# A change to a kernel

A Trainium2 kernel in raw Bass. Each change is traced through the code before it is run; then its result is given, and at the end why.

## The inputs

From the reference program:

~~~python
D_MODEL = 1024
BATCH = 1
SEQ = 256
DEPTH = 4
MEM_LEN = 256
N_MIXERS = 3
MIX_W = 3 * D_MODEL // 4
XATTN_HEADS = 4
XATTN_W = D_MODEL - MIX_W
XATTN_HD = XATTN_W // XATTN_HEADS
DA_HD = 64
DA_HEADS = MIX_W // (2 * DA_HD)
Q_BLOCK = 128
N_BUCKETS = 32
MAX_DISTANCE = 128
HG_DK = 128
HG_HEADS = MIX_W // HG_DK
HG_DV = MIX_W // HG_HEADS
HG_CHUNK = 64
CONV_W = 3
D_FF = ((8 * D_MODEL // 3 + 255) // 256) * 256
LN_EPS = 1e-5
ALPHA = (2 * DEPTH) ** 0.25
BETA = (8 * DEPTH) ** -0.25
N_ATTN = (DEPTH + 2) // 3
N_HGRN = (DEPTH + 1) // 3
N_CONV = DEPTH // 3
ATTN_IN = 3 * MIX_W + XATTN_W
HGRN_IN = 5 * MIX_W + XATTN_W
CONV_IN = 3 * MIX_W + XATTN_W
kernel_name = 'hybrid_diffattn_hgrn2_shortconv_encoder'
_drawn_inputs = setup_inputs
def setup_inputs(seed: int = 0) -> dict:
    key = jax.random.key(seed)
    ks = jax.random.split(key, 18)
    def nrm(k, shape, scale):
        return jax.random.normal(k, shape, jnp.float32) * scale
    return {
        'x': nrm(ks[0], (BATCH, SEQ, D_MODEL), 1.0),
        'mem': nrm(ks[1], (BATCH, MEM_LEN, D_MODEL), 1.0),
        'rel_bias': nrm(ks[2], (N_BUCKETS, DA_HEADS), 0.5),
        'attn_w_in': nrm(ks[3], (N_ATTN, D_MODEL, ATTN_IN), D_MODEL ** -0.5),
        'attn_lambda': nrm(ks[4], (N_ATTN, 4, DA_HD), 0.1),
        'attn_subln': 1.0 + nrm(ks[5], (N_ATTN, 2 * DA_HD), 0.02),
        'hgrn_w_in': nrm(ks[6], (N_HGRN, D_MODEL, HGRN_IN), D_MODEL ** -0.5),
        'hgrn_lower_bound': 1.0 + nrm(ks[7], (DEPTH, 2, MIX_W), 0.1),
        'hgrn_norm': 1.0 + nrm(ks[8], (N_HGRN, MIX_W), 0.02),
        'conv_w_in': nrm(ks[9], (N_CONV, D_MODEL, CONV_IN), D_MODEL ** -0.5),
        'conv_w': nrm(ks[10], (N_CONV, CONV_W, MIX_W), CONV_W ** -0.5),
        'mem_w_kv': nrm(ks[11], (DEPTH, D_MODEL, 2 * XATTN_W), D_MODEL ** -0.5),
        'w_o': nrm(ks[12], (DEPTH, D_MODEL, D_MODEL), BETA * D_MODEL ** -0.5),
        'ln_gain': 1.0 + nrm(ks[13], (DEPTH, 2, D_MODEL), 0.02),
        'ln_bias': nrm(ks[14], (DEPTH, 2, D_MODEL), 0.02),
        'ffn_w_up': nrm(ks[15], (DEPTH, D_MODEL, 2 * D_FF), D_MODEL ** -0.5),
        'ffn_conv': nrm(ks[16], (DEPTH, CONV_W, 2 * D_FF), CONV_W ** -0.5),
        'ffn_w_down': nrm(ks[17], (DEPTH, D_FF, D_MODEL), BETA * D_FF ** -0.5),
    }
def setup_inputs(seed=0):
    import zlib
    import numpy as np
    out = dict(_drawn_inputs(seed))
    spreads = {}
    factors = {'attn_subln': 8.0, 'hgrn_lower_bound': 8.0, 'hgrn_norm': 25.421}
    for name, (base, spread) in spreads.items():
        noise = np.random.default_rng([zlib.crc32(name.encode()), seed]).standard_normal(out[name].shape)
        drawn = base * np.exp(spread * noise) if base else spread * noise
        out[name] = __import__('jax').numpy.asarray(drawn.astype(out[name].dtype))
    for name, factor in factors.items():
        out[name] = (out[name] * factor).astype(out[name].dtype)
    return out
~~~

## The kernel

This version passes the check below. Parts that the changes do not touch are left out, as marked.

~~~python
import math
from contextlib import ExitStack
import numpy as np
import concourse.bass as bass
from concourse import mybir
P = 128
SEQ = 256
D = 1024
KT = D // P
TT = SEQ // P
DEPTH = 4
MIX = 768
HEADS = MIX // P
PAIRS = HEADS // 2
XH = 4
XHD = 64
XW = XH * XHD
HD = 64
NB = 32
MAXD = 128
DFF = 2816
GROUPS = DFF // (2 * P)
UPT = 2 * DFF // P
EPS = 1e-5
ALPHA = (2 * DEPTH) ** 0.25
UNIT = 8 * P
WARM_UP = 2
WARM_NORM = 6
RAW, SPLIT, AHEAD = 5, 5, 4
LEVELS = 8
ALU = mybir.AluOpType
ACT = mybir.ActivationFunctionType
# ... lines 33 to 35 left out
AX = mybir.AxisListType.X
def layer_kind(layer):
    return ("attn", "hgrn", "conv")[layer % 3]
def make_schedule():
    chunks, items = [], []
    rounded = set()
    def round_early(u):
        rounded.add(u)
        items.append(("hi", u))
    def split_units(u):
        items.extend([("lo", u)] if u in rounded else [("hi", u), ("lo", u)])
    late = []
    LATER = {"UA": "taps", "UB": "taps"}
    def chunk(form, role, layer, index, between=(), after=(), held=False, late_unit=False):
# ... lines 50 to 75 left out
    for layer in range(DEPTH):
        kind = layer_kind(layer)
        it = lambda name, *a: (name, layer, *a)
# ... lines 79 to 83 left out
        if kind == "attn":
            order = [("F", "QK", h) for h in range(HEADS)] + [("T", "V", 0), ("T2", "V", 1), ("T2", "V", 2)]
            at = {0: [it("xlog", 0), it("xlog", 1)], 1: [it("xexp", 0)],
                  2: [it("xexp", 1), it("xprob", 0), it("xswap", 0), it("xfetch", 0)],
                  3: [it("xprob", 1), it("xswap", 1), it("xfetch", 1)],
                  5: [it("log", 0), it("log", 1)], 6: [it("exp", 0)], 7: [it("exp", 1)],
                  8: [it("prob", 0), it("swap", 0)],
                  9: [it("prob", 1), it("swap", 1), it("fetch", 0), it("fetch", 1), it("log", 2), it("log", 3)],
                  10: [it("exp", 2)], 11: [it("exp", 3), it("prob", 2), it("swap", 2), it("fetch", 2), it("xpv", 0), it("xpv", 1)],
                  12: [it("prob", 3), it("swap", 3), it("fetch", 3), it("spread", 0)],
                  13: [it("spread", 1), it("log", 4), it("log", 5)],
                  14: [it("pv", 0), it("pv", 1), it("ms", 0), it("exp", 4)],
                  15: [it("tok", 0), ("seed", 2 * layer, 1), it("exp", 5), it("prob", 4)],
                  16: [it("spread", 2)], 17: [it("scale", 0), it("prob", 5), it("spread", 3)],
                  18: [it("pv", 2), it("pv", 3), it("turnw", 4)], 19: [it("turnw", 5), it("ms", 1), it("tok", 1)],
                  20: [it("pv", 4), it("pv", 5), it("scale", 1)], 21: [it("ms", 2), it("tok", 2)], 22: [it("scale", 2)]}
            at[14].append(("seed", 2 * layer, 0))
            if layer == 0:
                order[1:1] = [("F", "KM", 0), ("T", "VM", 0)]
                at = {h + 4: row for h, row in at.items()}
                at[5].append(("prepare",))
# ... lines 105 to 182 left out
def trunk_kernel(nc, stream, x, x_t, mem_t, rel_bias, ln, lam, subln, lower, hnorm, cconv, fconv,
# ... lines 184 to 192 left out
    role_ord, seen = {}, {}
    for c, (form, role, layer, index) in enumerate(chunks):
        role_ord[c] = seen.get(role, 0)
        seen[role] = role_ord[c] + 1
    sig_ord = {c: n for n, c in enumerate(c for c, ch in enumerate(chunks) if ch[1] in ("FF", "FB", "HQ", "HG"))}
    value_ord = {}
    for c, (form, role, layer, index) in enumerate(chunks):
# ... lines 200 to 202 left out
    ordinal, seen = {}, {}
    for pos, item in enumerate(items):
        ordinal[pos] = seen.get(item[0], 0)
        seen[item[0]] = ordinal[pos] + 1
# ... lines 207 to 213 left out
    logit_name = [i[0] for i in items if i[0] in ("xlog", "log")]
    head_logit = [n for n, name in enumerate(logit_name) if name == "log"]
    exp_ord = {pos: n for n, pos in enumerate(p for p, i in enumerate(items) if i[0] in ("xexp", "exp"))}
    logits_of = {item[1]: logit_ord[pos] + 1 for pos, item in enumerate(items) if pos in logit_ord}
    prob_pos = [pos for pos, i in enumerate(items) if i[0] in ("xprob", "prob")]
    prob_ord = {(items[pos][0][:-4],) + items[pos][1:]: n for n, pos in enumerate(prob_pos)}
    swap_count, swap_ord, turned_ord, seen = {}, {}, {}, {}
    for item in items:
        if item[0] in ("xswap", "swap"):
            n = prob_ord[("x" if item[0][0] == "x" else "",) + item[1:]]
            swap_count[n] = seen[n % 2] = seen.get(n % 2, 0) + 1
            swap_ord[n] = len(swap_ord) + 1
        elif item[0] == "turnw":
            n = prob_ord["", item[1], item[2]]
            turned_ord[n] = len(turned_ord) + 1
    def weights_of(item):
        return prob_ord[("x" if item[0][0] == "x" else "",) + item[1:]]
    EARLY_TURNS = {(m, 1) for m in range(2 * DEPTH - 1)}
    turn_ord = {}
    for item in items:
        if item[0] == "turn":
# ... lines 235 to 240 left out
    for pos, item in enumerate(items):
# ... lines 242 to 247 left out
            banks = ()
        elif name in ("turn", "xturn"):
            banks = (0, 1)
        elif (name == "early" and item[2] == 0 or name == "half" and item[2] == 0 and item[1] not in early) and (
                chunks[item[1]][1] in ("UA", "UB") or item[1] in xq_wide | qk_wide):
            banks = (proj_ord[item[1]] % 2,)
        elif name in ("turnw", "bias_rows"):
            banks = (0,)
        elif name == "scale" and layer_kind(item[1]) == "attn":
            banks = (item[2] % 2,)
        elif name == "pv" and item[2] == 4:
            banks = (0,)
        elif name == "hpv" and item[2] + 1 < PAIRS:
# ... lines 261 to 265 left out
        elif name in ("scale", "hpv") or (name == "pv" and item[2] % 2 == 0):
# ... lines 267 to 278 left out
    with ExitStack() as ctx:
        def sb(name, shape, dt=F32):
            return ctx.enter_context(nc.sbuf_tensor(name, shape, dt))
        def sem(name):
            return ctx.enter_context(nc.semaphore(name))
        PAIR = [ctx.enter_context(nc.psum_tensor(f"pair{b}", [P, 2, 512], F32)) for b in range(2)]
        PROJ, SIDE = [t[:, 0, :] for t in PAIR], [t[:, 1, :] for t in PAIR]
        ACC_PAIR = [ctx.enter_context(nc.psum_tensor(f"acc{b}", [P, 2, 512], F32)) for b in range(2)]
        ACC = [t[:, i, :] for t in ACC_PAIR for i in range(2)]
# ... lines 288 to 304 left out
        with ExitStack() as place:
            def here(name, shape, dt=F32):
                return place.enter_context(nc.sbuf_tensor(name, shape, dt))
            prob = here("prob", [P, 2, 2, 2, SEQ])
            xprobT = here("xprobT", [P, 4 * SEQ])
        with ExitStack() as place:
            gate = here("gate", [P, PAIRS, 512])
            OD = here("od", [P, PAIRS, 2, 2, P])
# ... lines 313 to 339 left out
        QD, KE, TOT = [[t[:, d] for d in range(2)] for t in (qd, ke, tot)]
        q0 = sb("q0", [P, HEADS, SEQ])
        ksum = sb("ksum", [P, HEADS, SEQ])
        DG = sb("dg", [P, PAIRS, 2, 2, P])
# ... lines 344 to 346 left out
        ident = sb("ident", [P, P])
# ... lines 348 to 373 left out
        def level_keys(p):
            return ex[:].rearrange("p a b c s -> p (a b c s)")[:, p * 512:(p + 1) * 512]
        def crossed(of, lower, start, count, b):
            other = HEADS * SEQ
            return bass.AP(tensor=of, offset=lower * other + start,
                           ap=[[2 * other, P], [2 * b, count // (2 * b)], [b + (1 - 2 * lower) * other, 2], [1, b]])
        def block_parts(of, p, b, upper, count):
            other = HEADS * SEQ
            return bass.AP(tensor=of, offset=2 * p * SEQ + upper * b,
                           ap=[[2 * other, P], [other + (1 - 2 * upper) * b, 2], [2 * b, SEQ // b],
                               [1 if count else 0, b]])
        def head_out(layer, p):
            return QD[0][:, 2 * p:2 * p + 2, :].rearrange("p h s -> p (h s)") if layer == 1 else a_out[:, p, :]
        def head_sq(layer, p):
            return QD[1][:, 2 * p:2 * p + 2, :].rearrange("p h s -> p (h s)") if layer == 1 else a_sq[:, p, :]
        raw_landed = [sem(f"raw_landed{i}") for i in range(RAW)]
        hi_ready, lo_ready, unit_done = sem("hi_ready"), sem("lo_ready"), sem("unit_done")
        first_hi, first_lo = sem("first_hi"), sem("first_lo")
        acc_done, seeded = sem("acc_done"), sem("seeded")
        x_landed = sem("x_landed")
        xT_landed = [sem(f"xT_landed{q}") for q in range(4)]
        first_landed = [sem(f"first_landed{u}") for u in range(4)]
        cut_hi, cut_lo = [{"x": sem(f"x_{name}"), "mem": sem(f"mem_{name}")} for name in ("hi", "lo")]
        mem_landed, ident_landed = [sem("mem_landed0"), sem("mem_landed1")], sem("ident_landed")
# ... lines 398 to 402 left out
        rows_done, rows_ready = sem("rows_done"), sem("rows_ready")
        xq_lower, qk_lower = sem("xq_lower"), sem("qk_lower")
        xq_ready, km_ready, vm_ready = sem("xq_ready"), sem("km_ready"), sem("vm_ready")
        qk_ready, v_ready, value_done = sem("qk_ready"), sem("v_ready"), sem("value_done")
        logits_done, max_ready, exp_ready = sem("logits_done"), sem("max_ready"), sem("exp_ready")
        xprob_ready, xprob_turned, xprobT_ready, swapped = sem("xprob_ready"), sem("xprob_turned"), sem("xprobT_ready"), sem("swapped")
        prob_ready, prob_turned, probT_ready = sem("prob_ready"), sem("prob_turned"), sem("probT_ready")
        head_landed = sem("head_landed")
        swap_stored = [sem(f"swap_stored{s}") for s in range(2)]
        swap_landed = [sem(f"swap_landed{s}") for s in range(2)]
        pv_done, xpv_done, sq_ready = sem("pv_done"), sem("xpv_done"), sem("sq_ready")
        ms_eps_ready, ms_r_ready, tok_ready = sem("ms_eps_ready"), sem("ms_r_ready"), sem("tok_ready")
        scale_done, scale_hi, scale_read, mix_ready, xmix_ready = sem("scale_done"), sem("scale_hi"), sem("scale_read"), sem("mix_ready"), sem("xmix_ready")
# ... lines 416 to 425 left out
        scratch = nc.dram_tensor("bias_scratch", [HEADS, 512], F32, kind="Internal").ap()
        swap_scratch = [nc.dram_tensor(f"swap_scratch{n}", [4, 4, 32, 256 if items[pos][0] == "xprob" else 128], F32, kind="Internal").ap()
# ... lines 428 to 434 left out
        SMALL = 16 * (len(small) - 4 + 1)
        def first_of(layer, roles):
            return next(c for c, ch in enumerate(chunks) if ch[2] == layer and ch[1] in roles)
        load_gains = {}
        for layer in range(DEPTH):
            load_gains[first_of(layer, ("XQ",)) + 8] = 2 * layer
            load_gains[first_of(layer, ("UA",)) + 8] = 2 * layer + 1
        def act_of(form, role, layer, index):
            if role in ("KM", "VM"):
                return [lambda k, s: memT_hi[:, k, s], lambda k, s: memT_lo[:, k, s]]
            if role == "WO":
                return [lambda k, s: mixT_hi[:, 2 * index[1] + k, s], lambda k, s: mixT_lo[:, 2 * index[1] + k, s]]
            if role == "DN":
                g = index[1] % 2
                return [lambda k, s: gT_hi[:, g, k, s], lambda k, s: gT_lo[:, g, k, s]]
            return [lambda k, s: xT_hi[:, k, s], lambda k, s: xT_lo[:, k, s]]
        def norms_before(layer, role):
            return 2 * layer + (1 if role in ("UA", "UB") else 0)
        def proj_read(n):
            c = proj_chunk[n]
            form, role, layer, index = chunks[c]
            u = role_ord[c]
            return {"XQ": lambda: (xq_ready, u + 1), "KM": lambda: (km_ready, u + 1), "VM": lambda: (vm_ready, u + 1),
                    "QK": lambda: (qk_ready, u + 1), "V": lambda: (v_ready, value_ord[layer, index] + 1),
                    "HV": lambda: (v_ready, value_ord[layer, index] + 1),
                    "UA": lambda: (hid_ready, 2 * u + 1), "UB": lambda: (hid_ready, 2 * u + 2),
                    "FF": lambda: (sig_ready, sig_ord[c] + 1), "FB": lambda: (sig_ready, sig_ord[c] + 1),
                    "HQ": lambda: (sig_used, sig_ord[c] + 1), "HG": lambda: (sig_used, sig_ord[c] + 1),
                    "CG": lambda: (prod_ready, u + 1), "CB": lambda: (gb_read, u + 1)}[role]()
        def values_of(layer, p):
            return value_ord[layer, 0 if p == 0 else 2] + 1
        def logits_read(n):
            return (exp_ready if logit_name[n] == "xlog" else max_ready), n + 1
        def side_read(b, n):
# ... lines 469 to 477 left out
            if name == "scale":
                return (mix_ready, PAIRS * item[1] + item[2] + 1) if layer_kind(item[1]) == "attn" else (scale_read, item[2] + 1)
            if name == "level":
                return (off_ready, item[2] + 1) if item[3] == LEVELS else (level_read[item[2]], item[3] + 1)
            if name in ("pv", "hpv"):
                return sq_ready, pair_ord[item[1], item[2] if name == "hpv" else item[2] // 2] + 1
            if name == "turnw":
                return probT_ready, turned_ord[prob_ord["", item[1], item[2]]]
            return {"bias_rows": rows_ready, "xpv": xmix_ready}[name], u + 1
        def scale_hi_count(layer, p):
            return sum(1 for i in items if i[0] == "scale" and layer_kind(i[1]) == "attn" and i[1:] <= (layer, p))
        def x_count(m, t, h):
            return 2 * (TT * m + t) + h + 1
        def ex_free(n):
            if n in swap_count:
                return swap_stored[n % 2], 64 * swap_count[n]
            return xprob_ready, items[prob_pos[n]][2] + 1
        def swap_source(n):
            s = n % 2
            return (ex[:, s] if items[prob_pos[n]][0] == "xprob" else prob[:, s, 1:2]).rearrange("p i t s -> p (i t s)")
        def swap_target(n):
            name, layer, h = items[prob_pos[n]]
            if name == "prob":
                place = a_sq[:, 1 + h % 2]
            elif h:
                place = xprobT[:]
            elif layer_kind(layer) == "attn":
                place = probT[:, 4:6].rearrange("p h t k s -> p (h t k s)")
            else:
                place = prob[:, 0].rearrange("p i t s -> p (i t s)")
            return place.rearrange("p (a e) -> p a e", a=4)
        def side_bank(pos, k=0):
            return SIDE[side_ord[pos, k][0]]
        def turn_bank(pos, b):
            return ACC[b] if items[pos][1:3] in EARLY_TURNS else side_bank(pos, b)
        def quarter(of, q):
            at = q % 2 * 512
            return of[:, q // 2, at:at + 512].rearrange("p (k s) -> p k s", k=2)
        def turn_parts(item):
            return range(2) if len(item) == 3 else item[3:]
        block = ctx.enter_context(nc.Block())
        @block.sync
        def _(sp):
            def load_unit(u):
                sp.dma_start(raw[:, u % RAW, :], stream[u // 2, :, (u % 2) * UNIT:(u % 2 + 1) * UNIT]).then_inc(
                    raw_landed[u % RAW], 16)
# ... lines 524 to 534 left out
            def load_bias():
                sp.dma_start(bias[:], bass.AP(tensor=scratch.tensor, offset=1,
                                              ap=[[1, P], [512, HEADS], [1, 384]])).then_inc(bias_landed, 16)
            def next_unit(u):
# ... lines 539 to 562 left out
                if u == RAW + 6:
                    sp.wait_ge(rows_ready, 1)
                    sp.dma_start(scratch, bias_rows[:]).then_inc(rows_out, 16)
                if u == RAW + 8:
                    sp.wait_ge(rows_out, 16)
# ... lines 568 to 571 left out
            for item in items:
# ... lines 573 to 577 left out
                elif name in ("xswap", "swap"):
                    n = weights_of(item)
                    sp.wait_ge(swapped, swap_ord[n])
                    for a in range(4):
                        rows = slice(32 * a, 32 * a + 32)
                        sp.dma_start(swap_scratch[n][a].rearrange("b i e -> i b e"), swap_source(n)[rows].rearrange(
                            "i (b e) -> i b e", b=4)).then_inc(swap_stored[n % 2], 16)
                elif name in ("xfetch", "fetch"):
                    n = weights_of(item)
                    if swap_count[n] > 1:
                        sp.wait_ge(swap_landed[n % 2], 16 * (swap_count[n] - 1))
                    if name == "fetch" and item[2] >= 2:
                        sp.wait_ge(head_landed, 4 * (item[1] // 3) + item[2] - 1)
                    if name == "xfetch" and item[2] and item[1]:
                        sp.wait_ge(xpv_done, 2 * item[1])
                    sp.wait_ge(swap_stored[n % 2], 64 * swap_count[n])
                    sp.dma_start(swap_target(n), swap_scratch[n].rearrange("a b i e -> (b i) a e")).then_inc(swap_landed[n % 2], 16)
            for t in range(TT):
                for h in range(2):
                    at = slice(h * 512, (h + 1) * 512)
                    sp.wait_ge(x_ready, x_count(2 * DEPTH - 1, t, h))
                    sp.dma_start(out_dram[:, t, at], x_tok[:, t, at]).then_inc(out_landed, 16)
            sp.wait_ge(out_landed, 16 * 2 * TT)
        @block.tensor
        def _(pe):
            def side(pos, k=0):
                b, n = side_ord[pos, k]
                if n:
                    pe.wait_ge(*side_read(b, n - 1))
                return SIDE[b]
            def logits_banks(pos):
                n = logit_ord[pos]
                if n >= 2:
                    pe.wait_ge(*logits_read(n - 2))
                return ACC[2 * (n % 2)], ACC[2 * (n % 2) + 1]
            HI, LO = [(w_hi, xT_hi), (w_hi, xT_lo)], [(w_lo, xT_hi)]
# ... lines 614 to 752 left out
                    def add(c, ks, t, h):
                        b_hi, b_lo = act_of(*chunks[c])
                        n, tok, dst, at = chunks[c][3][0], slice(t * P, (t + 1) * P), ACC[2 * t + h][:], slice(h * 512, h * 512 + 512)
                        for k in ks:
                            slot = (2 * c + k) % SPLIT
                            end = n == chunks_of_sum - 1 and k == 1
                            pe.matmul(dst, b_hi(k, tok), w_hi[:, slot, at], start=False, stop=False, skip_group_check=True)
                            pe.matmul(dst, b_hi(k, tok), w_lo[:, slot, at], start=False, stop=False, skip_group_check=True)
                            last = pe.matmul(dst, b_lo(k, tok), w_hi[:, slot, at], start=False, stop=end, skip_group_check=True)
                        return last
# ... lines 763 to 783 left out
            def idle_work(count):
                for _ in range(count):
                    pe.matmul(ACC[0][:], zeros[:, 0:P], zeros[:], start=True, stop=True)
# ... lines 787 to 789 left out
            for pos, item in enumerate(items):
# ... lines 791 to 843 left out
                elif name == "xturn":
                    n = prob_ord["x", item[1], item[2]]
                    pe.wait_ge(xprob_ready, ordinal[pos] + 1)
                    for i in range(2):
                        bank = side(pos, i)
                        for k in range(2):
                            for t in range(TT):
                                last = pe.transpose(bank[:, k * SEQ + t * P:k * SEQ + (t + 1) * P],
                                                    prob[:, n % 2, i, t, k * P:(k + 1) * P], ident[:])
                        last.then_inc(xprob_turned, 1)
                elif name == "turnw":
                    layer, h = item[1:]
                    n = prob_ord["", layer, h]
                    if ordinal[pos] == 0:
                        pe.wait_ge(ident_landed, 16)
                    pe.wait_ge(prob_ready, ordinal[pos] + 1)
                    bank = side(pos)
                    for k in range(2):
                        for t in range(TT):
                            last = pe.transpose(bank[:, k * SEQ + t * P:k * SEQ + (t + 1) * P],
                                                prob[:, n % 2, 0, t, k * P:(k + 1) * P], ident[:])
                    last.then_inc(prob_turned, 1)
                elif name == "xpv":
                    layer, pr = item[1:]
                    u = ordinal[pos]
                    n = weights_of(item)
                    if n in swap_count:
                        pe.wait_ge(swap_landed[n % 2], 16 * swap_count[n])
                        weights = swap_target(n).rearrange("p a (i t k j) -> p i k t a j", i=2, t=2, k=2)
                    else:
# ... lines 874 to 877 left out
                    for k in range(2):
                        for i in range(2):
                            last = pe.matmul(bank[64 * i:64 * i + 64, 0:SEQ].rearrange("p (t a j) -> p t a j", t=2, a=4),
                                             vm[:, k, (2 * pr + i) * XHD:(2 * pr + i + 1) * XHD],
                                             weights[:, i, k], start=(k == 0), stop=(k == 1))
                    last.then_inc(xpv_done, 1)
                elif name == "pv":
                    layer, h = item[1:]
                    n = weights_of(item)
                    if n in turned_ord:
                        pe.wait_ge(probT_ready, turned_ord[n])
                    else:
                        pe.wait_ge(head_landed, 4 * (layer // 3) + h + 1)
                    pe.wait_ge(v_ready, values_of(layer, h // 2))
                    bank = side(pos) if h % 2 == 0 else side_bank(pv_pos[layer, h // 2])
                    for t in range(TT):
                        at = ((h % 2) * TT + t) * P
                        for k in range(2):
                            last = pe.matmul(bank[:, at:at + P], probT[:, h, t, k, :],
# ... lines 897 to 913 left out
                elif name == "scale":
                    layer, p = item[1:]
                    if ordinal[pos] == 0:
                        pe.wait_ge(ident_landed, 16)
                    pe.wait_ge(tok_ready, ordinal[pos] + 1)
                    bank = side(pos)
                    for j in range(4):
# ... lines 921 to 948 left out
        def _(act):
            def round_unit(u):
                act.wait_ge(raw_landed[u % RAW], 16 * (u // RAW + 1))
                if u >= SPLIT:
                    act.wait_ge(unit_done, u - SPLIT + 1)
                nc.scalar.activation(w_hi[:, u % SPLIT, :], raw[:, u % RAW, :], ACT.Copy).then_inc(hi_ready, 1)
# ... lines 955 to 1054 left out
            for pos, item in enumerate(items):
# ... lines 1056 to 1082 left out
                elif name == "turn":
                    what, t = item[1:3]
                    n = turn_ord[what, t]
                    for b in turn_parts(item):
                        act.wait_ge(turned, 2 * n + b + 1)
                        nc.scalar.activation(xT_hi[:, 4 * b:4 * b + 4, t * P:(t + 1) * P],
                                             turn_bank(pos, b)[:].rearrange("p (k s) -> p k s", k=4),
                                             ACT.Copy).then_inc(turn_hi, 1)
                elif name == "seed":
                    m, t = item[1], item[2]
# ... lines 1093 to 1098 left out
                    for h in range(2):
# ... lines 1100 to 1103 left out
                        nc.scalar.activation(ACC[2 * t + h][:], x_tok[:, t, h * 512:(h + 1) * 512], ACT.Copy,
                                             scale=ALPHA).then_inc(seeded, 1)
                elif name == "bias_rows":
                    act.wait_ge(rows_done, 1)
                    nc.scalar.activation(bias_rows[:], side_bank(pos)[0:HEADS, :], ACT.Copy).then_inc(
                        rows_ready, 1)
                elif name in ("xexp", "exp"):
# ... lines 1111 to 1123 left out
                elif name == "xturn":
                    for i in range(2):
                        act.wait_ge(xprob_turned, 2 * ordinal[pos] + i + 1)
                        if item[2]:
                            act.wait_ge(xpv_done, 2 * item[1] + 1)
                        nc.scalar.activation(xprobT[:, i * 512:(i + 1) * 512], side_bank(pos, i)[:], ACT.Copy).then_inc(xprobT_ready, 1)
                elif name == "turnw":
                    act.wait_ge(prob_turned, ordinal[pos] + 1)
                    nc.scalar.activation(probT[:, item[2]], side_bank(pos)[:].rearrange(
                        "p (k t s) -> p t k s", k=2, t=2), ACT.Copy).then_inc(probT_ready, 1)
                elif (name == "pv" and item[2] % 2) or name == "hpv":
                    p = item[2] // 2 if name == "pv" else item[2]
                    act.wait_ge(pv_done, pair_ord[item[1], p] + 1)
                    bank = side_bank(pv_pos[item[1], p])
                    nc.scalar.activation(head_out(item[1], p), bank[:], ACT.Copy)
                    for j in range(4):
# ... lines 1140 to 1143 left out
                elif name == "scale" and layer_kind(item[1]) == "attn":
                    layer, p = item[1:]
                    act.wait_ge(scale_done, ordinal[pos] + 1)
                    nc.scalar.activation(mixT_hi[:, 2 * p:2 * p + 2, :], side_bank(pos)[:].rearrange("p (a s) -> p a s", a=2),
                                         ACT.Copy, scale=sub_gain[:, min(layer, 1):min(layer, 1) + 1]).then_inc(scale_hi, 1)
                elif name == "keys":
                    p, n = item[2], item[3]
# ... lines 1151 to 1155 left out
                    nc.scalar.activation(level_keys(p).rearrange("p (n two b) -> p n two b", two=2, b=b),
                                         crossed(ke, 0, 2 * p * SEQ, 512, b), ACT.Copy).then_inc(keys_ready[p], 1)
                elif name == "level" and item[3] == LEVELS:
                    p = item[2]
                    act.wait_ge(level_done[p], LEVELS + 1)
                    nc.scalar.activation(OD[:, p], side_bank(pos)[:].rearrange(
                        "p (i k s) -> p i k s", i=2, k=2), ACT.Copy).then_inc(off_ready, 1)
        @block.vector
        def _(dve):
            v = nc.vector
            steps = [0]
            def link(ins):
                steps[0] += 1
                ins.then_inc(dve_step, 1)
                dve.wait_ge(dve_step, steps[0])
            def lo_unit(u):
                dve.wait_ge(hi_ready, u + 1)
                if u >= SPLIT:
                    dve.wait_ge(unit_done, u - SPLIT + 1)
                v.tensor_tensor(w_lo[:, u % SPLIT, :], raw[:, u % RAW, :], w_hi[:, u % SPLIT, :].bitcast(F32),
                                ALU.subtract).then_inc(lo_ready, 1)
            def split(hi, lo, src, done):
                link(v.tensor_copy(hi, src))
                v.tensor_tensor(lo, src, hi.bitcast(F32), ALU.subtract).then_inc(done, 1)
            def taps(dst, src, weights):
                for i in range(len(dst)):
                    last = v.scalar_tensor_tensor(dst[i][:, 1:SEQ], src[i][:, 0:SEQ - 1], weights(0, i),
                                                  dst[i][:, 1:SEQ], ALU.mult, ALU.add)
                link(last)
                for i in range(len(dst)):
                    last = v.scalar_tensor_tensor(dst[i][:, 0:SEQ - 1], src[i][:, 1:SEQ], weights(2, i),
                                                  dst[i][:, 0:SEQ - 1], ALU.mult, ALU.add)
                return last
            def two(ap):
                return ap.rearrange("p (a s) -> p a s", a=2)
# ... lines 1191 to 1232 left out
            def first_queries(c):
                p, bank = chunks[c][3], PROJ[proj_ord[c] % 2]
                dve.wait_ge(sig_ready, sig_ord[c] + 1)
                v.scalar_tensor_tensor(q0[:, 2 * p:2 * p + 2, :], two(bank[:]), P ** -0.5, two(sig[:, 0, :]), ALU.mult,
                                       ALU.mult).then_inc(sig_used, 1)
            def outgate(c):
                dve.wait_ge(sig_ready, sig_ord[c] + 1)
                v.tensor_tensor(gate[:, chunks[c][3], :], PROJ[proj_ord[c] % 2][:], sig[:, 0, :], ALU.mult).then_inc(sig_used, 1)
            def key_sums(layer, p):
                mine = slice(2 * p, 2 * p + 2)
                dve.wait_ge(sig_used, sig_ord[first_of(layer, ("FF",)) + 3 * p + 1] + 1)
                v.tensor_tensor(ksum[:, mine, :], KE[0][:, mine, :], KE[1][:, mine, :], ALU.add).then_inc(fw_ready[p], 1)
            def queries(layer, p, d):
                mine = slice(2 * p, 2 * p + 2)
                dve.wait_ge(sig_used, sig_ord[first_of(layer, ("FF",)) + 3 * p + 2] + 1)
                v.tensor_tensor(QD[d][:, mine, :], q0[:, mine, :], two(TOT[d][:, 512 * p:512 * p + 512]), ALU.mult).then_inc(
                    fw_ready[p], 1)
# ... lines 1250 to 1266 left out
            def grow_blocks(p, n):
                b = 2 ** (n - 1)
                def parts(of, upper, count):
                    return block_parts(of, p, b, upper, count)
                dve.wait_ge(fw_ready[p], 3 * n)
                v.tensor_tensor(parts(ke, 0, b), parts(ke, 0, b), parts(tot, 1, 0), ALU.mult).then_inc(fw_ready[p], 1)
                v.tensor_tensor(parts(qd, 1, b), parts(qd, 1, b), parts(tot, 0, 0), ALU.mult).then_inc(fw_ready[p], 1)
                dve.wait_ge(fw_ready[p], 3 * n + 2)
                whole = bass.AP(tensor=tot, offset=2 * p * SEQ, ap=[[2 * HEADS * SEQ, P], [HEADS * SEQ, 2], [2 * b, SEQ // b]])
                lower = bass.AP(tensor=tot, offset=2 * p * SEQ + b, ap=[[2 * HEADS * SEQ, P], [HEADS * SEQ, 2], [2 * b, SEQ // b]])
                v.tensor_tensor(whole, whole, lower, ALU.mult).then_inc(fw_ready[p], 1)
# ... lines 1278 to 1306 left out
            for pos, item in enumerate(items):
# ... lines 1308 to 1359 left out
                elif name == "norm":
                    m, t = item[1], item[2]
                    dve.wait_ge(gains_landed, 16 * (m + 1))
                    def centre(h):
                        at = slice(h * 512, (h + 1) * 512)
                        link(v.scalar_tensor_tensor(y_tok[:, t, at], ACC[2 * t + h][:], mean_var[:, t, 0:1], gains[:, 0, at],
                                                    ALU.subtract, ALU.mult))
                    def scale(h):
                        at = slice(h * 512, (h + 1) * 512)
                        v.scalar_tensor_tensor(x_tok[:, t, at], y_tok[:, t, at], rstd[:, t:t + 1], gains[:, 1, at],
                                               ALU.mult, ALU.add).then_inc(x_ready, 1)
                    centre(0)
                    dve.wait_ge(rstd_ready, TT * m + t + 1)
                    scale(0)
                    centre(1)
# ... lines 1375 to 1393 left out
                elif name in ("xprob", "prob"):
                    n = weights_of((name.replace("prob", "swap"),) + item[1:])
                    s = n % 2
                    dve.wait_ge(exp_ready, n + 1)
                    if n >= 2:
                        before, layer, h = items[prob_pos[n - 2]]
                        if before == "prob" and n - 2 in swap_count:
                            dve.wait_ge(swap_stored[s], 64 * swap_count[n - 2])
                        elif before == "prob":
                            dve.wait_ge(prob_turned, turned_ord[n - 2])
                        elif n - 2 not in swap_count:
                            dve.wait_ge(xprob_turned, 2 * h + 2)
                        elif h == 0 and layer_kind(layer) != "attn":
                            dve.wait_ge(xpv_done, 2 * layer + 1)
                    link(v.reciprocal(row_inv[:, s, :], row_sum[:, s, :]))
                    if name == "xprob":
# ... lines 1410 to 1417 left out
                    else:
# ... lines 1419 to 1421 left out
                            last = v.tensor_scalar(prob[:, s, 1, t, :], ex[:, s, 0, t, :], row_inv[:, s, t:t + 1], None,
                                                   ALU.mult)
                        link(last)
                        for t in range(TT):
                            last = v.scalar_tensor_tensor(prob[:, s, 0, t, :], ex[:, s, 1, t, :], row_inv[:, s, 2 + t:3 + t],
                                                          prob[:, s, 1, t, :], ALU.mult, ALU.add)
                        if n in swap_count:
                            link(last)
                        else:
                            last.then_inc(prob_ready, 1)
                elif name in ("xswap", "swap"):
                    n = weights_of(item)
                    of = prob[:, n % 2] if name == "xswap" else prob[:, n % 2, 0:1]
                    v.transpose(swap_source(n).rearrange("p (b c j) -> p c b j", b=4, j=32),
                                of.rearrange("p i t (k b j) -> p (i t k) b j", k=2, j=32)).then_inc(swapped, 1)
                elif name == "xpv":
                    kt = 2 * PAIRS + item[2]
                    dve.wait_ge(xpv_done, ordinal[pos] + 1)
                    split(mixT_hi[:, kt, :], mixT_lo[:, kt, :], side_bank(pos)[:, 0:SEQ], xmix_ready)
                elif name == "ms":
                    p = item[2]
                    dve.wait_ge(sq_ready, ordinal[pos] + 1)
                    v.tensor_scalar(ms_eps[:, p, :], ms_sum[:, p, :], 1.0 / P, EPS, ALU.mult, ALU.add).then_inc(
                        ms_eps_ready, 1)
                elif name == "tok":
                    layer, p = item[1:]
                    dve.wait_ge(ms_r_ready, ordinal[pos] + 1)
                    rows = head_out(layer, p).rearrange("p (j e) -> p j e", j=4)
                    v.tensor_tensor(rows, rows, ms_r[:, p, :].rearrange("p (j one) -> p j one", one=1).broadcast_to([P, 4, P]),
                                    ALU.mult).then_inc(tok_ready, 1)
                elif name == "scale":
                    layer, p = item[1:]
                    dve.wait_ge(scale_done, ordinal[pos] + 1)
                    bank = side_bank(pos)
                    if layer_kind(layer) == "attn":
# ... lines 1457 to 1487 left out
        def _(pool):
            steps = [0]
            def link(ins):
                steps[0] += 1
                ins.then_inc(pool_step, 1)
                pool.wait_ge(pool_step, steps[0])
            for pos, item in enumerate(items):
                name = item[0]
                if name == "stats":
                    m, t = item[1], item[2]
                    pool.wait_ge(var_ready, TT * m + t + 1)
                    if m == 0 and t == 0:
                        pool.wait_ge(consts_ready, 3)
                    nc.gpsimd.tensor_tensor(rstd[:, t:t + 1], var_eps[:, t:t + 1], minus_half[:, 0:1], ALU.pow).then_inc(
                        rstd_ready, 1)
                elif name == "ms":
                    p, u = item[2], ordinal[pos]
                    pool.wait_ge(ms_eps_ready, u + 1)
                    nc.gpsimd.tensor_tensor(ms_r[:, p, :], ms_eps[:, p, :], minus_half[:], ALU.pow).then_inc(ms_r_ready, 1)
                elif name == "spread":
                    n = prob_ord["", item[1], item[2]]
                    pool.wait_ge(swap_landed[n % 2], 16 * swap_count[n])
                    nc.gpsimd.tensor_copy(probT[:, item[2]].rearrange("p t k (a j) -> p (t k) a j", a=4),
                                          swap_target(n).rearrange("p a (c j) -> p c a j", j=32)).then_inc(head_landed, 1)
def stream_layout(inputs):
    chunks, _ = make_schedule()
    stream = np.empty((len(chunks), P, 2 * UNIT), np.float32)
    def tiles(w, cols):
        for i, col in enumerate(cols):
            yield i, w[:, col:col + P].reshape(KT, P, P).transpose(1, 0, 2).reshape(P, KT * P)
    for c, (form, role, layer, index) in enumerate(chunks):
        j = layer // 3
        w_in = {"attn": "attn_w_in", "hgrn": "hgrn_w_in", "conv": "conv_w_in"}[layer_kind(layer)]
        w = {"KM": "mem_w_kv", "VM": "mem_w_kv", "WO": "w_o", "UA": "ffn_w_up", "UB": "ffn_w_up",
             "DN": "ffn_w_down"}.get(role)
        w = inputs[w][layer] if w else inputs[w_in][j]
        if form == "O":
            stream[c] = w[index[1] * 256:(index[1] + 1) * 256].reshape(2, P, D).transpose(1, 0, 2).reshape(P, 2 * UNIT)
            continue
        col = {"KM": 0, "VM": XW, "XQ": w.shape[1] - XW, "V": 2 * MIX + 256 * (1 if form == "T2" else index), "HV": MIX + 256 * (1 if form == "T2" else index),
               "HQ": 256 * index, "HG": 2 * MIX + 256 * index, "FF": 3 * MIX + 256 * index,
               "FB": 4 * MIX + 256 * index, "CB": 256 * index, "UA": 256 * index, "UB": DFF + 256 * index}.get(role)
        if form == "T2":
            rows = slice((index - 1) * 512, index * 512)
            stream[c] = w[rows, col:col + 512].reshape(4, P, 512).transpose(1, 0, 2).reshape(P, 2 * UNIT)
            continue
        if form == "T":
            stream[c] = w[:, col:col + 256].reshape(KT, P, 256).transpose(1, 0, 2).reshape(P, 2 * UNIT)
            continue
        cols = {"QK": (P * index, MIX + P * index), "CG": (MIX + P * index, 2 * MIX + P * index)}.get(role)
        if c < 2:
            for i, first in enumerate(cols or (col, col + P)):
                block = w[:, first:first + P].reshape(2, KT // 2, P, P).transpose(2, 0, 1, 3)
                for h in range(2):
                    stream[h].reshape(P, 2, KT // 2, 2, P)[:, c, :, i] = block[:, h]
            continue
        for i, tile in tiles(w, cols or (col, col + P)):
            stream[c, :, i * KT * P:(i + 1) * KT * P] = tile
    return stream
def features_first(tokens):
    return tokens.reshape(SEQ, KT, P).transpose(2, 1, 0).reshape(P, KT * SEQ)
# ... lines 1549 to 1564 left out
    return np.eye(P, dtype=np.float32), onehot, masks
def kernel(**inputs):
# ... lines 1567 to 1569 left out
    ident, onehot, masks = shape_constants()
# ... lines 1571 to 1584 left out
    args = {k[3:]: nc.dram_tensor(k, v.shape, mybir.dt.from_np(v.dtype), kind="ExternalInput").ap()
            for k, v in arrays.items()}
    out = nc.dram_tensor("out_0", (1, SEQ, D), F32, kind="ExternalOutput").ap()
# ... lines 1588 to 1591 left out
~~~

## The check

Each version is built for the chip and then run in the instruction-level simulator with its race detector on. The run must end, and the outputs must be finite and agree with the reference within bounds. A version can fail by a data race, a semaphore race, a deadlock, NaN or inf, wrong values, a read of memory that it has not written, or a refusal by the build. The simulator fills memory that was never written with NaN and refuses most reads of bytes that still belong to an earlier tile.

## Change 1, to the kernel above

~~~diff
--- before.py
+++ after.py
@@ -92,10 +92,10 @@
                   10: [it("exp", 2)], 11: [it("exp", 3), it("prob", 2), it("swap", 2), it("fetch", 2), it("xpv", 0), it("xpv", 1)],
                   12: [it("prob", 3), it("swap", 3), it("fetch", 3), it("spread", 0)],
                   13: [it("spread", 1), it("log", 4), it("log", 5)],
-                  14: [it("pv", 0), it("pv", 1), it("ms", 0), it("exp", 4)],
-                  15: [it("tok", 0), ("seed", 2 * layer, 1), it("exp", 5), it("prob", 4)],
-                  16: [it("spread", 2)], 17: [it("scale", 0), it("prob", 5), it("spread", 3)],
-                  18: [it("pv", 2), it("pv", 3), it("turnw", 4)], 19: [it("turnw", 5), it("ms", 1), it("tok", 1)],
+                  14: [it("pv", 0), it("pv", 1), it("ms", 0), it("exp", 4), it("prob", 4), it("swap", 4), it("tok", 0),
+                       it("exp", 5), it("prob", 5), it("swap", 5)],
+                  15: [("seed", 2 * layer, 1)], 16: [it("spread", 2)], 17: [it("scale", 0), it("spread", 3), it("fetch", 4)],
+                  18: [it("pv", 2), it("pv", 3), it("fetch", 5), it("spread", 4)], 19: [it("ms", 1), it("tok", 1), it("spread", 5)],
                   20: [it("pv", 4), it("pv", 5), it("scale", 1)], 21: [it("ms", 2), it("tok", 2)], 22: [it("scale", 2)]}
             at[14].append(("seed", 2 * layer, 0))
             if layer == 0:
@@ -217,15 +217,12 @@
     logits_of = {item[1]: logit_ord[pos] + 1 for pos, item in enumerate(items) if pos in logit_ord}
     prob_pos = [pos for pos, i in enumerate(items) if i[0] in ("xprob", "prob")]
     prob_ord = {(items[pos][0][:-4],) + items[pos][1:]: n for n, pos in enumerate(prob_pos)}
-    swap_count, swap_ord, turned_ord, seen = {}, {}, {}, {}
+    swap_count, swap_ord, seen = {}, {}, {}
     for item in items:
         if item[0] in ("xswap", "swap"):
             n = prob_ord[("x" if item[0][0] == "x" else "",) + item[1:]]
             swap_count[n] = seen[n % 2] = seen.get(n % 2, 0) + 1
             swap_ord[n] = len(swap_ord) + 1
-        elif item[0] == "turnw":
-            n = prob_ord["", item[1], item[2]]
-            turned_ord[n] = len(turned_ord) + 1
     def weights_of(item):
         return prob_ord[("x" if item[0][0] == "x" else "",) + item[1:]]
     EARLY_TURNS = {(m, 1) for m in range(2 * DEPTH - 1)}
@@ -251,7 +248,7 @@
         elif (name == "early" and item[2] == 0 or name == "half" and item[2] == 0 and item[1] not in early) and (
                 chunks[item[1]][1] in ("UA", "UB") or item[1] in xq_wide | qk_wide):
             banks = (proj_ord[item[1]] % 2,)
-        elif name in ("turnw", "bias_rows"):
+        elif name == "bias_rows":
             banks = (0,)
         elif name == "scale" and layer_kind(item[1]) == "attn":
             banks = (item[2] % 2,)
@@ -385,7 +382,7 @@
         def head_out(layer, p):
             return QD[0][:, 2 * p:2 * p + 2, :].rearrange("p h s -> p (h s)") if layer == 1 else a_out[:, p, :]
         def head_sq(layer, p):
-            return QD[1][:, 2 * p:2 * p + 2, :].rearrange("p h s -> p (h s)") if layer == 1 else a_sq[:, p, :]
+            return QD[1][:, 2 * p:2 * p + 2, :].rearrange("p h s -> p (h s)") if layer == 1 else a_sq[:, 0, :]
         raw_landed = [sem(f"raw_landed{i}") for i in range(RAW)]
         hi_ready, lo_ready, unit_done = sem("hi_ready"), sem("lo_ready"), sem("unit_done")
         first_hi, first_lo = sem("first_hi"), sem("first_lo")
@@ -406,7 +403,6 @@
         qk_ready, v_ready, value_done = sem("qk_ready"), sem("v_ready"), sem("value_done")
         logits_done, max_ready, exp_ready = sem("logits_done"), sem("max_ready"), sem("exp_ready")
         xprob_ready, xprob_turned, xprobT_ready, swapped = sem("xprob_ready"), sem("xprob_turned"), sem("xprobT_ready"), sem("swapped")
-        prob_ready, prob_turned, probT_ready = sem("prob_ready"), sem("prob_turned"), sem("probT_ready")
         head_landed = sem("head_landed")
         swap_stored = [sem(f"swap_stored{s}") for s in range(2)]
         swap_landed = [sem(f"swap_landed{s}") for s in range(2)]
@@ -481,8 +477,6 @@
                 return (off_ready, item[2] + 1) if item[3] == LEVELS else (level_read[item[2]], item[3] + 1)
             if name in ("pv", "hpv"):
                 return sq_ready, pair_ord[item[1], item[2] if name == "hpv" else item[2] // 2] + 1
-            if name == "turnw":
-                return probT_ready, turned_ord[prob_ord["", item[1], item[2]]]
             return {"bias_rows": rows_ready, "xpv": xmix_ready}[name], u + 1
         def scale_hi_count(layer, p):
             return sum(1 for i in items if i[0] == "scale" and layer_kind(i[1]) == "attn" and i[1:] <= (layer, p))
@@ -587,7 +581,7 @@
                     if swap_count[n] > 1:
                         sp.wait_ge(swap_landed[n % 2], 16 * (swap_count[n] - 1))
                     if name == "fetch" and item[2] >= 2:
-                        sp.wait_ge(head_landed, 4 * (item[1] // 3) + item[2] - 1)
+                        sp.wait_ge(head_landed, HEADS * (item[1] // 3) + item[2] - 1)
                     if name == "xfetch" and item[2] and item[1]:
                         sp.wait_ge(xpv_done, 2 * item[1])
                     sp.wait_ge(swap_stored[n % 2], 64 * swap_count[n])
@@ -851,18 +845,6 @@
                                 last = pe.transpose(bank[:, k * SEQ + t * P:k * SEQ + (t + 1) * P],
                                                     prob[:, n % 2, i, t, k * P:(k + 1) * P], ident[:])
                         last.then_inc(xprob_turned, 1)
-                elif name == "turnw":
-                    layer, h = item[1:]
-                    n = prob_ord["", layer, h]
-                    if ordinal[pos] == 0:
-                        pe.wait_ge(ident_landed, 16)
-                    pe.wait_ge(prob_ready, ordinal[pos] + 1)
-                    bank = side(pos)
-                    for k in range(2):
-                        for t in range(TT):
-                            last = pe.transpose(bank[:, k * SEQ + t * P:k * SEQ + (t + 1) * P],
-                                                prob[:, n % 2, 0, t, k * P:(k + 1) * P], ident[:])
-                    last.then_inc(prob_turned, 1)
                 elif name == "xpv":
                     layer, pr = item[1:]
                     u = ordinal[pos]
@@ -883,11 +865,7 @@
                     last.then_inc(xpv_done, 1)
                 elif name == "pv":
                     layer, h = item[1:]
-                    n = weights_of(item)
-                    if n in turned_ord:
-                        pe.wait_ge(probT_ready, turned_ord[n])
-                    else:
-                        pe.wait_ge(head_landed, 4 * (layer // 3) + h + 1)
+                    pe.wait_ge(head_landed, HEADS * (layer // 3) + h + 1)
                     pe.wait_ge(v_ready, values_of(layer, h // 2))
                     bank = side(pos) if h % 2 == 0 else side_bank(pv_pos[layer, h // 2])
                     for t in range(TT):
@@ -1127,10 +1105,6 @@
                         if item[2]:
                             act.wait_ge(xpv_done, 2 * item[1] + 1)
                         nc.scalar.activation(xprobT[:, i * 512:(i + 1) * 512], side_bank(pos, i)[:], ACT.Copy).then_inc(xprobT_ready, 1)
-                elif name == "turnw":
-                    act.wait_ge(prob_turned, ordinal[pos] + 1)
-                    nc.scalar.activation(probT[:, item[2]], side_bank(pos)[:].rearrange(
-                        "p (k t s) -> p t k s", k=2, t=2), ACT.Copy).then_inc(probT_ready, 1)
                 elif (name == "pv" and item[2] % 2) or name == "hpv":
                     p = item[2] // 2 if name == "pv" else item[2]
                     act.wait_ge(pv_done, pair_ord[item[1], p] + 1)
@@ -1397,10 +1371,8 @@
                     dve.wait_ge(exp_ready, n + 1)
                     if n >= 2:
                         before, layer, h = items[prob_pos[n - 2]]
-                        if before == "prob" and n - 2 in swap_count:
+                        if before == "prob":
                             dve.wait_ge(swap_stored[s], 64 * swap_count[n - 2])
-                        elif before == "prob":
-                            dve.wait_ge(prob_turned, turned_ord[n - 2])
                         elif n - 2 not in swap_count:
                             dve.wait_ge(xprob_turned, 2 * h + 2)
                         elif h == 0 and layer_kind(layer) != "attn":
@@ -1425,10 +1397,7 @@
                         for t in range(TT):
                             last = v.scalar_tensor_tensor(prob[:, s, 0, t, :], ex[:, s, 1, t, :], row_inv[:, s, 2 + t:3 + t],
                                                           prob[:, s, 1, t, :], ALU.mult, ALU.add)
-                        if n in swap_count:
-                            link(last)
-                        else:
-                            last.then_inc(prob_ready, 1)
+                        link(last)
                 elif name in ("xswap", "swap"):
                     n = weights_of(item)
                     of = prob[:, n % 2] if name == "xswap" else prob[:, n % 2, 0:1]
@@ -1507,6 +1476,8 @@
                 elif name == "spread":
                     n = prob_ord["", item[1], item[2]]
                     pool.wait_ge(swap_landed[n % 2], 16 * swap_count[n])
+                    if item[2] >= 4:
+                        pool.wait_ge(xpv_done, 2 * item[1] + 1)
                     nc.gpsimd.tensor_copy(probT[:, item[2]].rearrange("p t k (a j) -> p (t k) a j", a=4),
                                           swap_target(n).rearrange("p a (c j) -> p c a j", j=32)).then_inc(head_landed, 1)
 def stream_layout(inputs):
~~~

### Trace

1. The hunks in diff order.
- Schedule: `turnw` 4 and 5 go. `swap`, `fetch` and `spread` 4 and 5 come. `exp` 5, `prob` 4, `prob` 5 and `tok` 0 move into row 14, and the seeds now follow them.
- `turned_ord` goes, and `turnw` leaves the `banks` rule (SIDE bank 0).
- `head_sq` for layers 0 and 3 becomes `a_sq[:, 0, :]` for every pair.
- Semaphores `prob_ready`, `prob_turned` and `probT_ready` go, with the `side_read` case for `turnw`.
- SP `fetch` and PE `pv` count `head_landed` with `HEADS` instead of 4.
- The PE and ACT `turnw` bodies go.
- DVE `prob` always waits on `swap_stored` after a `prob`, and always links its last instruction.
- Pool `spread` for heads 4 and 5 waits on `xpv_done`.

2. Numbering. Layer 0 has xprob n=0,1 and prob h at n=2+h, so heads 4 and 5 are n=6 and 7. Each is the fourth swap of its parity: `swap_count` is 1,2,3,4 for n=0,2,4,6, and likewise for odd n. Layers 1 and 2 take n=8 to 11. Layer 3 takes n=12 to 19, with heads 4 and 5 at n=18 and 19.

3. `head_landed` counts. `spread` now runs six times per attn layer, in head order.
- Layer 0: fetch 2 waits for 1, fetch 3 for 2, fetch 4 for 3, fetch 5 for 4. Layer 3: fetch 2 waits for 7 and fetch 5 for 10.
- Fetch h overwrites `a_sq[:, 1 + h % 2]`, last read by spread h-2, which makes the count 6*(layer//3)+h-1. These are exactly the waited values.
- `pv` waits for 6*(layer//3)+h+1: 1..6, then 7..12. Constant and increments agree.

4. Can `swap_stored` or `swap_landed` mix two transfers? `prob` 4 (n=6) waits `swap_stored[0]` >= 192, all four stores of n=4, before `swap` 4 can increment `swapped`; the n=6 stores then reach 256. Fetch 4 waits `swap_landed[0]` >= 48 and `swap_stored[0]` >= 256, and spread 4 waits 64. The Trainium skill's DMA page says only the full count proves landing, and a later DMA's early increments can fill a count; here the earlier transfer is complete before the next starts on either semaphore. Slot 1 (n=7) and layer 3 go the same way.

5. `prob` and `swap` on DVE. `prob` writes `prob[:, s, 1]`, links, then writes `prob[:, s, 0]` reading `prob[:, s, 1]`. The unconditional `link(last)` orders that before `v.transpose` reads `prob[:, s, 0:1]` and writes `prob[:, s, 1:2]`. The earlier store reading `prob[:, s, 1]` was awaited at `swap_stored`. For layer 1's n=8, `before` is "prob" and 256 is awaited on slot 0, a value that is reached.

6. Does spread 4 overwrite cross-attention weights? For attn layers `swap_target` of xprob 0 is `probT[:, 4:6]`, read by `xpv` 0 on PE. The added wait `xpv_done >= 2*layer+1` gives 1 in layer 0 and 7 in layer 3. `xpv` increments twice per layer, so `xpv` 0 has then finished. That fetch itself landed before `xpv` 0 read it. No overlap remains.

7. Sharing `a_sq[:, 0]` among three pairs. ACT writes squares there (lines 1140 to 1143 are left out; the printed `ms` consumer reads `ms_sum`, not the squares). Are pair 1's writes ordered after pair 0's? PE `scale` 0 waits `tok_ready`, which follows `ms_r_ready`, `ms_eps_ready` and `sq_ready` 1; `pv` 2 follows on PE, and ACT waits `pv_done` 2. For pair 2, `scale` 1 comes after `pv` 4, so that route is not available. Another is: row 19 puts `ms` 1 before `spread` 5 on Pool, and Pool `ms` 1 waits `ms_eps_ready` 2, hence `sq_ready` 2. `pv` 5 waits `head_landed` 6, and ACT waits `pv_done` 3. So this is ordered by semaphores as well. Fetches touch only `a_sq[:, 1]` and `a_sq[:, 2]`, which no attn square writes now.

8. Waits lost with the `turnw` blocks.
- `ident_landed` on PE: the first `scale`, ordinal 0, still waits for it, and it runs in layer 0 before any printed `xturn`.
- ACT's `prob_turned` wait told ACT that DVE had finished reading `ex`, which layer 1's `xexp` rewrites. ACT still waits `pv_done` 3, which follows `head_landed` 6, `swap_landed`, `swap_stored`, `swapped` and thus `prob` 4 and 5. The order survives.
- PE's `prob_ready` and `probT_ready`: `pv` 4 and 5 read `probT` after `head_landed` 5 and 6, from the Pool instructions that wrote it.
- DVE's `prob_turned` became the `swap_stored` wait of step 5.

9. `ex_free` for n=6 and 7 previously returned `xprob_ready` with 5 or 6; it now returns `swap_stored`, 256. Its callers are left out. The new value is attained and lies after DVE's reads, so such a wait would be harmless.

10. PSUM. Without `turnw`, `pv` 4 on SIDE 0 follows the previous bank 0 user, and `side` waits for that one's reader: `mix_ready` if it is `scale` 0. `scale` 2 on bank 0 then waits `sq_ready` for pair 2. `side_ord` is rebuilt from the items, so removal leaves no stale index. Parts of the bank table are left out.

11. Seeds against logits. Log 4 (n=6) uses ACC 0,1 and log 5 (n=7) ACC 2,3; seeds write ACC[2t+h]. For "log" a bank is released by `max_ready`, from row 13. The seeds previously stood before `exp` 5, so moving them later only loosens this. Their own waits are partly left out.

12. Deadlock, following row order.
- SP: swap 2, fetch 2, swap 3, fetch 3, swap 4, swap 5, fetch 4, fetch 5. Fetch 4 (row 17) needs spread 2 (row 16); fetch 5 (row 18) needs spread 3 (row 17).
- Pool: spread 0, 1, `ms` 0, spread 2, 3, 4, `ms` 1, spread 5. Spread 4 (row 18, after `fetch` 5) needs fetch 4 and `xpv` 0 (row 11).
- DVE row 14: `ms` 0, `prob` 4, `swap` 4, `tok` 0, `prob` 5, `swap` 5. `tok` 0 needs Pool `ms` 0, which needs the earlier DVE `ms` 0. `prob` 5 needs ACT's earlier `exp` 5 and the store of swap 3 (row 12).
- PE `pv` 4 and 5 (row 20) need spreads of rows 18 and 19.
Every printed new wait points to an earlier item. SP's load-ahead waits in `next_unit` are left out.

13. Legality. Spreads 4 and 5 are the same SBUF-to-SBUF Pool copy as heads 0 to 3, with 512 elements per partition. PSUM is not involved. `swap_scratch[n]` for prob is [4,4,32,128], matching 512 elements. `probT[:, 4]` and `probT[:, 5]` exist. Storage does not grow. The head 4 and 5 values follow the same block transpose as heads 0 to 3, so the layout read by `pv` matches.

14. Weighing. No fault stands on the printed lines. The riskiest new access is spread 4 and 5 writing `probT[:, 4:6]`, closed by `pool.wait_ge(xpv_done, 2 * item[1] + 1)`. Next is the shared `a_sq[:, 0]`, closed through `ms` 1 preceding `spread` 5 on Pool. The remaining risk lies in left-out lines on bank tables and `exp`. The forecast is that the version passes.

Verdict before the run: it passes the check (chance of passing: 86 in 100).

### Result

The version passed the check. It also gave the right result on a Trainium2 chip.

## Why change 1 passed

A near version failed with a data race:

~~~text
RaceCondition: Single-core race (core 0)
WRITE(a_sq) without proper synchronization with prior op WRITE(a_sq) that updates swap_landed0 to 64, but this WRITE only waited on swap_landed0 >= 48. The prior op is SDMA packets on HWDGE queue of SP (qSPDynamicHW) engines 0,1,2,3,4,5,6,7,8,9,10,11,12,13,14,15 (#94 on engine 0).
Prior Instruction I-199 :  SP DMACopy wait:S[swap_stored0]>=256 out=[dt.float32@a_sq_set+512:[[1536, 128], [128, 4], [1, 128]]] in=[dt.float32@swap_scratch6_set:[[128, 128], [16384, 4], [1, 128]]] queue=qSPDynamicHW mode=Copy oob_is_err=True cce_op=AluOpType.bypass single_packet=False ant_dge_precooked=True  update:S[swap_landed0]+=16
[cut]
~~~

From that version to this one:

~~~diff
--- before.py
+++ after.py
@@ -383,5 +383,5 @@
             return QD[0][:, 2 * p:2 * p + 2, :].rearrange("p h s -> p (h s)") if layer == 1 else a_out[:, p, :]
         def head_sq(layer, p):
-            return QD[1][:, 2 * p:2 * p + 2, :].rearrange("p h s -> p (h s)") if layer == 1 else a_sq[:, p, :]
+            return QD[1][:, 2 * p:2 * p + 2, :].rearrange("p h s -> p (h s)") if layer == 1 else a_sq[:, 0, :]
         raw_landed = [sem(f"raw_landed{i}") for i in range(RAW)]
         hi_ready, lo_ready, unit_done = sem("hi_ready"), sem("lo_ready"), sem("unit_done")
~~~

The change most easily breaks on `a_sq`, which holds both fetched head weights and squared head outputs. `swap_target` puts fetch h in `a_sq[:, 1 + h % 2]`, so new fetches 4 and 5 use slots 1 and 2. The line that keeps it right is `head_sq` returning `a_sq[:, 0, :]`.

The near version kept `a_sq[:, p, :]`. Its message names the fetch of `swap_scratch6` (n=6, head 4), written at `a_sq` offset 512, slot 1, and raising `swap_landed0` to 64. The later write had waited only for 48. Its instruction is cut off, but the repair changes only `head_sq`, so it is a write of squares, and slot 1 under `a_sq[:, p, :]` is pair 1's. `pv` 2 and 3 wait for `head_landed` 3 and 4, and spread 2 behind them waits 16*3 = 48. Nothing there waits for fetch 4.

The code decides the rule: a later write into a DMA's target must be ordered after that DMA's full landing. In the kernel before the change `a_sq[:, p, :]` was safe, because only heads 0 to 3 were fetched and pair 1's `pv` 3 waited for `head_landed` 4, after spread 3.

Slot 0 is never a fetch target, and its reuse across pairs is ordered through `tok_ready` and then Pool's `ms` 1 before `spread` 5.

The trace in hindsight. Step 7 decided it: "Fetches touch only `a_sq[:, 1]` and `a_sq[:, 2]`, which no attn square writes now". The near run confirms that this separation is needed. Its ranking in step 14, behind the `probT[:, 4:6]` write, is not tested by that run.

Recounted: `swap_count` 4 for n=6, four stores a swap at 16 each, so 64 a swap and 256 in all, landing 64, `head_landed` 1 to 6 and 7 to 12.

Step 13's "Storage does not grow" rests on the partly left-out `swap_scratch` list; SBUF gains no buffer. Steps 7, 9, 10, 11 and 12 rested partly on left-out square writes, `exp` callers, bank rules, seed waits and `next_unit`. The pass settles those doubts for the checker, and the chip result was right as well.

To carry over. When a change adds DMA fetches into slots of a shared buffer, list every other writer and reader of those slots and check that each either is ordered before that fetch starts or after it has landed in full (a writer also after the last read of the fetched data), or is moved to a slot no fetch uses.
